# A change to a kernel

A Trainium2 kernel in raw Bass. Each change is traced through the code before it is run; then its result is given, and at the end why.

## The inputs

From the reference program:

~~~python
D_MODEL = 1024
BATCH = 1
SEQ = 512
DEPTH = 1
HEAD_DIM = 64
NSA_HEADS = D_MODEL // (2 * HEAD_DIM)
NSA_KV_GROUPS = max(1, NSA_HEADS // 4)
NSA_HPG = NSA_HEADS // NSA_KV_GROUPS
NSA_CMP_LEN = 32
NSA_CMP_STRIDE = 16
NSA_CMP_HID = 128
NSA_SEL_BLOCK = 64
NSA_SEL_TOP = 16
NSA_WINDOW = 512
NSA_Q_CHUNK = 64
MOBA_HEADS = D_MODEL // (2 * HEAD_DIM)
MOBA_BLOCK = 256
MOBA_TOP = 3
MOBA_Q_CHUNK = 32
N_EXPERTS = 32
TOP_K = 4
D_FF = 1024
SWIGLU_LIMIT = 7.0
SWIGLU_ALPHA = 1.702
MOE_BLOCK = 128
EPS = 1e-6
NEG = -1e30
FORCE_SCORE = 1e4
NSA_W = NSA_HEADS * HEAD_DIM
NSA_KV_W = NSA_KV_GROUPS * HEAD_DIM
MOBA_W = MOBA_HEADS * HEAD_DIM
MIX_W = NSA_W + MOBA_W
IN_WIDTHS = (NSA_W, NSA_KV_W, NSA_KV_W, NSA_KV_W, NSA_KV_W, NSA_KV_W, NSA_KV_W,
             3 * NSA_HEADS, MOBA_W, MOBA_W, MOBA_W)
IN_W = sum(IN_WIDTHS)
_gather_blocks = jax.vmap(jax.vmap(lambda blocks, idx: blocks[idx]))
MIX_WIDTH = D_MODEL
DA_HEADS = 4
DA_QK_DIM = 64
DA_V_DIM = 2 * DA_QK_DIM
def setup_inputs(seed=0):
    out = dict(first_inputs(seed))
    for name, value in second_inputs(seed + 1).items():
        if name != "x":
            out[name + "_2"] = value
    return out
def setup_inputs(seed=0):
    import zlib
    import numpy as np
    out = dict(_drawn_inputs(seed))
    spreads = {}
    factors = {'ada_b': 3.011,
     'ln1_g': 8.0,
     'ln2_g': 4.075,
     'nsa_q_gain': 8.0,
     'nsa_k_gain': 8.0,
     'nsa_cmp_pos': 3.671,
     'moba_q_gain': 8.0,
     'moba_k_gain': 8.0,
     'router_b': 4.09,
     'exp_b1': 8.0,
     'exp_b2': 8.0,
     'norm_w_2': 3.894,
     'q_norm_w_2': 8.0,
     'k_norm_w_2': 8.0,
     'lambda_q1_2': 8.0,
     'lambda_k1_2': 8.0,
     'lambda_q2_2': 5.86,
     'lambda_k2_2': 4.655,
     'subln_w_2': 8.0}
    for name, (base, spread) in spreads.items():
        noise = np.random.default_rng([zlib.crc32(name.encode()), seed]).standard_normal(out[name].shape)
        drawn = base * np.exp(spread * noise) if base else spread * noise
        out[name] = jnp.asarray(drawn.astype(out[name].dtype))
    for name, factor in factors.items():
        out[name] = (out[name] * factor).astype(out[name].dtype)
    return out
~~~

## The kernel

This version passes the check below. Parts that the changes do not touch are left out, as marked.

~~~python
from contextlib import ExitStack
import concourse.bass as bass
from concourse import mybir
F32 = mybir.dt.float32
I32 = mybir.dt.int32
U32 = mybir.dt.uint32
ALU = mybir.AluOpType
ACT = mybir.ActivationFunctionType
X = mybir.AxisListType.X
P = 128
S = 512
D = 1024
# ... lines 13 to 18 left out
CMP_N = 32
CMP_L, CMP_STRIDE = 32, 16
NEXP, TOPK, FF = 32, 4, 1024
CAP = 128
# ... lines 23 to 40 left out
    at, before = FIRST_SLOT, {}
    for name, part, n in plan:
        before[name, part] = at
# ... lines 44 to 46 left out
    after = [("w_in_2", i, 1) for i in range(14)] + [("w_out_2", i, 1) for i in range(4)]
    at = moe + SLOTS * NEXP
    for name, part, n in after:
        before[name, part] = at
# ... lines 51 to 53 left out
    quads = [4] + [4, 2, 3] * 3 + [3, 2, 3] * 7 + [2]
# ... lines 55 to 61 left out
def two_block_layer(nc, x, vec_rows_in, misc_in, ada_w, w_in, nsa_cmp_pos, nsa_cmp_w1, nsa_cmp_w2, w_out, router_w,
                    exp_w1, exp_b1, exp_w2, exp_b2, w_in_2, w_out_2, out):
    PLAN, AFTER, PLACE, MOE0 = chunk_plan()
    QUADS, RANK_AT = expert_places()
    ROWS_BY = [QUAD * sum(QUADS[:n]) for n in range(NEXP + 1)]
    PARTS_BY = [sum(QUADS[:n]) for n in range(NEXP + 1)]
    h2_dram = nc.dram_tensor("h2_rows", (S, D), F32, kind="Internal").ap()
    y_dram = nc.dram_tensor("expert_sums", (JUNK + CAP, D), F32, kind="Internal").ap()
    with ExitStack() as ctx:
# ... lines 71 to 74 left out
        bank = [ctx.enter_context(nc.psum_tensor(f"bank{i}", [P, 512], F32)) for i in range(8)]
        ring = sb("ring", [P, SLOTS, 8, SW])
        ringf = ring[:, :, :, :].rearrange("p s k c -> p (s k c)")
        resT = sb("resT", [P, ND, S])
# ... lines 79 to 85 left out
        mod = sb("mod", [P, 48])
# ... lines 87 to 136 left out
        xgT = [room(1024 + D * n, [ND, CAP]) for n in range(2)]
# ... lines 138 to 140 left out
        route = room(4608, [NT, NEXP, 4])
# ... lines 142 to 166 left out
        meta = sb("meta", [P, 4])
# ... lines 168 to 219 left out
        xt_t, xt_ok = sem("xt_t"), sem("xt_ok")
# ... lines 221 to 232 left out
        class BlockSignals:
            def __init__(self, n):
                self.hot, self.idx, self.meta, self.src, self.got, self.xt, self.xt_ok = (
                    sem(n + w) for w in ("hot", "idx", "meta", "src", "got", "xt", "xt_ok"))
                self.u, self.u_in, self.g, self.sig, self.act, self.at, self.at_ok = (
                    sem(n + w) for w in ("u", "u_in", "g", "sig", "act", "at", "at_ok"))
                self.rows, self.dst, self.y, self.y_ok, self.put, self.free = (
                    sem(n + w) for w in ("rows", "dst", "y", "y_ok", "put", "free"))
        main, over = BlockSignals("m_"), BlockSignals("o_")
# ... lines 242 to 250 left out
        b2_t, b2_ok = sem("b2_t"), sem("b2_ok")
# ... lines 252 to 277 left out
        def t_job(name, part, col, dst, g=None, scale=None):
            return dict(kind="T", name=name, part=part, col=col, dst=dst,
                        how="norm" if g is not None else "plain", g=g, scale=scale)
        def v_job(name, part, col, width, i0, dst, how="plain"):
            return dict(kind="V", name=name, part=part, col=col, width=width, i0=i0, dst=dst, how=how,
# ... lines 283 to 285 left out
        nsa_jobs += [dict(kind="G", how="sigmoid", dst=nsa_gate[:, :, :], name=None, g=None, scale=None)]
# ... lines 287 to 406 left out
        def act_project(act, link, jobs, after={}):
# ... lines 408 to 424 left out
        def dve_project(dve, link, jobs, after={}):
            for j in jobs:
                if j["how"] == "plain":
                    dve.wait_ge(z_done, j["at"] + 1)
                    if j["scale"] is not None:
                        ins = dve.tensor_scalar(j["dst"], job_z(j), j["scale"], None, ALU.mult)
                    else:
                        ins = dve.tensor_copy(j["dst"], job_z(j))
                else:
                    dve.wait_ge(z_r, j["r_at"] + 1)
                    if j["how"] == "norm":
                        g = gain[:, j["g"]:j["g"] + 1]
                        refine_root_of(dve, link, job_r(j), mean_bank(j)[:, :], 1.0, sq[j["norm_at"] % 2])
                        ins = dve.scalar_tensor_tensor(out=j["dst"], in0=job_z(j), scalar=g, in1=job_r(j),
                                                       op0=ALU.mult, op1=ALU.mult)
                    elif j["how"] == "silu":
                        ins = dve.tensor_tensor(j["dst"], job_z(j), job_r(j), ALU.mult)
                    else:
                        ins = dve.tensor_copy(j["dst"], job_r(j))
# ... lines 444 to 447 left out
        for br in range(2):
            for h in [0, 4, 1, 5, 2, 6, 3, 7]:
                half = HD * (h // 4)
                for i in range(NT):
                    nsa_steps.append(dict(
# ... lines 453 to 455 left out
                        over=nsa_gate[:, i, 3 * h + br + 1:3 * h + br + 2], dst=omix[:, i, HD * h:HD * h + HD], add=True))
        for h in range(HEADS):
            half = HD * (h % 2)
            for i in range(NT):
                moba_steps.append(dict(
# ... lines 461 to 463 left out
                    over=None, dst=omix[:, i, 512 + HD * h:512 + HD * h + HD], add=False))
        for h in range(4):
            for i in range(NT):
                da_steps.append(dict(
# ... lines 468 to 470 left out
                    bias=bias4[:, h, 384 - P * i:384 - P * i + S], dst=omix[:, i, P * h:P * h + P]))
# ... lines 472 to 554 left out
        def dve_attend(dve, link, steps, beside=False):
            def accumulate(st):
# ... lines 557 to 565 left out
                if st["add"]:
                    ins = dve.scalar_tensor_tensor(out=st["dst"], in0=bank[6 + n % 2][:, st["v0"]:st["v0"] + st["vw"]], scalar=c,
                                                   in1=st["dst"], op0=ALU.mult, op1=ALU.add)
                else:
                    ins = dve.tensor_scalar(st["dst"], bank[6 + n % 2][:, st["v0"]:st["v0"] + st["vw"]], c, None, ALU.mult)
# ... lines 571 to 634 left out
        def dve_da(dve, link):
# ... lines 636 to 645 left out
            def take(st):
                dve.wait_ge(o_done, st["at"] + 1)
                dve.tensor_copy(st["dst"], bank[6 + st["at"] % 2][:, 0:P]).then_inc(o_acc, 1)
# ... lines 649 to 662 left out
        def act_norm(act, link, r):
            for t in range(ND):
# ... lines 665 to 669 left out
                act.activation(sq[t % 2], resT[:, t, :], ACT.Square).then_inc(sq_ok, 1)
# ... lines 671 to 677 left out
        def dve_norm(dve, link, r, scale, done):
            dve.wait_ge(rstd_ok, r + 1)
            refine_root_of(dve, link, rr[0], bank[0][:, :], 1.0 / D, sq[0])
            for t in range(ND):
                dve.scalar_tensor_tensor(out=hT[:, t, :], in0=resT[:, t, :], scalar=scale[:, t:t + 1], in1=rr[0],
# ... lines 683 to 710 left out
        def result_rows(pe, t):
# ... lines 712 to 714 left out
            for i in range(NT):
                mm = pe.transpose(bank[5 + t % 2][:, P * i:P * i + P], resT[:, t, i * P:(i + 1) * P], ident[:, :])
# ... lines 717 to 721 left out
        def dve_out(dve, r, scale, res0):
            for n in range(ND):
                dve.wait_ge(out_t, ND * r + n + 1)
                if scale is None:
                    ins = dve.tensor_tensor(resT[:, n, :], bank[2 + n % 3][:, :], resT[:, n, :], ALU.add)
                else:
                    ins = dve.scalar_tensor_tensor(out=resT[:, n, :], in0=bank[2 + n % 3][:, :],
                                                   scalar=scale[:, n:n + 1], in1=resT[:, n, :], op0=ALU.mult, op1=ALU.add)
                ins.then_inc(res_ok, 1)
        B2_AT = range(10, 10 + ND)
        assert QUADS[-1] == 2
# ... lines 733 to 735 left out
        def _(sp):
            def rows(ap):
                return ap.rearrange("(k p) n -> p k n", p=P)
            def load(name, part, n, m):
# ... lines 740 to 754 left out
                dst = ring[:, slot(n), :, :]
                if name == "ada":
                    sp.dma_start(dst, rows(ada_w[0])[:, :, SW * part:SW * (part + 1)]).then_inc(landed[slot(n)], 16)
                elif name == "q_nsa":
                    for t in range(2):
                        for g in range(2):
                            c0 = HD * (2 * part + t + 4 * g)
                            sp.dma_start(dst[:, :, P * t + HD * g:P * t + HD * (g + 1)], rows(w_in[0])[:, :, c0:c0 + HD])\
                              .then_inc(landed[slot(n)] if (t, g) == (1, 1) else q_in, 16)
                elif name == "cmp_w1":
                    sp.dma_start(dst.rearrange("p k c -> p (k c)").rearrange("p (m h) -> p m h", h=P),
                                 nsa_cmp_w1[0, part].rearrange("(m q) h -> q m h", q=P)).then_inc(landed[slot(n)], 16)
                else:
# ... lines 768 to 771 left out
                    sp.dma_start(dst, rows(src[0])[:, :, c0:c0 + SW]).then_inc(landed[slot(n)], 16)
# ... lines 773 to 827 left out
        def _(pool):
# ... lines 829 to 858 left out
            for kv in range(2):
                pool.wait_ge(xt_ok, ND)
# ... lines 861 to 880 left out
            for n in range(NEXP):
                link(pool.memset(rank_at[:, n:n + 1], float(RANK_AT[n])))
                link(pool.memset(rows_at[:, n:n + 1], float(QUAD * QUADS[n])))
# ... lines 884 to 901 left out
            def put(sg, n, before, dst, quads):
                pool.wait_ge(sg.dst, n)
                for g in range(quads):
                    pool.wait_ge(sg.y_ok, before + (g + 1))
                    pool.sem_inc(waited_pool, 1)
                    pool.indirect_dma_start(y_quarters, bass.IndirectOffsetOnAxis(dst[:, g:g + 1], 0), ybuf[:, g, :],
# ... lines 908 to 914 left out
            fetch(main, 1, QUADS[0])
            pool.wait_ge(main.xt, 2)
            fetch(main, 2, QUADS[1])
            for n in range(NEXP + 1):
                if n + 2 < NEXP:
                    pool.wait_ge(main.xt, 2 * (n + 2))
                    fetch(main, n + 3, QUADS[n + 2])
                if 1 <= n < NEXP:
                    put(main, n, PARTS_BY[n - 1], dst_r[(n - 1) % 4], QUADS[n - 1])
# ... lines 924 to 937 left out
        def _(act):
# ... lines 939 to 952 left out
            for t in range(ND):
                act.wait_ge(xt_t, t + 1)
                act.activation(resT[:, t, :], bank[t % 4][:, :], ACT.Copy).then_inc(xt_ok, 1)
            act.dma_start(gate_w[:, :, :], w_in[0].rearrange("(k p) n -> p k n", p=P)[:, :, 1280:1304]).then_inc(gate_in, 16)
            act.wait_ge(consts, 10)
            act.wait_ge(xt_ok, ND)
# ... lines 959 to 961 left out
            act_shift(act, 0, mod[:, 0:8])
# ... lines 963 to 988 left out
            act_shift(act, 1, mod[:, 24:32])
# ... lines 990 to 1000 left out
            def rows_in(sg, n, to, quads):
                rows = QUAD * quads
                for a in range(2):
                    act.wait_ge(sg.xt, n + (a + 1))
                    act.activation(to[:, 4 * a:4 * a + 4, 0:rows],
                                   bank[6 + a][:, 0:4 * rows].rearrange("p (k q) -> p k q", k=4), ACT.Copy)\
                       .then_inc(sg.xt_ok, 1)
# ... lines 1008 to 1010 left out
            def hidden_in(sg, n, quads):
                for j in range(2):
                    act.wait_ge(sg.at, n + (j + 1))
                    act.activation(actT[:, j, 0:quads, :], bank[6 + j][:, 0:P * quads].rearrange("p (g t) -> p g t", t=P),
                                   ACT.Copy).then_inc(sg.at_ok, 1)
            def rows_done(sg, n, gate, quads):
                act.wait_ge(sg.dst, n)
                act.wait_ge(sg.y, n)
                for g in range(quads):
                    act.activation(ybuf[:, g, :], bank[4 + g // 2][:, SW * (g % 2):SW * (g % 2 + 1)], ACT.Copy,
                                   scale=gate[:, g, 2:3]).then_inc(sg.y_ok, 1)
            rows_in(main, 0, xgT[0], QUADS[0])
            for n in range(NEXP + 1):
                if n >= 1:
                    hidden_in(main, 2 * (n - 1), QUADS[n - 1])
                if n + 1 < NEXP:
                    rows_in(main, 2 * (n + 1), xgT[(n + 1) % 2], QUADS[n + 1])
                if n < NEXP:
                    gates_of(main, n + 1, QUADS[n])
                if n >= 1:
                    if n < NEXP:
                        if n >= 2:
                            act.wait_ge(main.free, n - 1)
                        rows_done(main, n, meta_r[(n - 1) % 4], QUADS[n - 1])
            act.wait_ge(main.dst, NEXP)
            act.wait_ge(main.y, NEXP)
            for g in range(QUADS[-1]):
# ... lines 1038 to 1042 left out
            with act.If(extra > 0):
                with act.Fori(0, extra) as o:
                    rows_in(over, o * 2, xgT[0], 4)
# ... lines 1046 to 1085 left out
        def _(pe):
# ... lines 1087 to 1114 left out
            for t in range(ND):
                if t >= 4:
                    pe.wait_ge(xt_ok, t - 3)
# ... lines 1118 to 1121 left out
            pe.wait_ge(xt_ok, ND)
# ... lines 1123 to 1140 left out
                    mm = pe.matmul(bank[6][:, P + HD * g:P + HD * g + HD], hid4[:, g, :, :].rearrange("p r n -> p (r n)"),
                                   cw2[:, 1, :], start=True, stop=True)
                mm.then_inc(c_pe, 1)
            def keys_turned():
                pe.wait_ge(c_dv, C_KN)
                pe.transpose(bank[5][:, 0:CMP_N], kc_n[:, :], ident[0:CMP_N, 0:CMP_N]).then_inc(c_pe, 1)
            def cmp_scores():
                pe.wait_ge(c_dv, C_KT)
                for g in range(2):
                    for n in range(4 * NT):
                        i, hh = n // 4, n % 4
                        mm = pe.matmul(bank[5 + g][:, CMP_N * n:CMP_N * (n + 1)],
                                       qkT[HD * g:HD * g + HD, hh, i * P:(i + 1) * P], kcT[HD * g:HD * g + HD, :],
                                       start=True, stop=True)
                    mm.then_inc(c_pe, 1)
            pe_project(pe, nsa_jobs, 0, {5: hidden_layer, 6: keys_values, 7: keys_turned, 8: cmp_scores})
            pe.wait_ge(z_free, nsa_jobs[-1]["at"] + 1)
            for g in range(2):
                pe.wait_ge(c_dv, C_P + g)
                for i in range(NT):
                    n = 4 * (NT * g + i)
                    mm = pe.transpose(bank[5 + g][:, P * i:P * i + P], cmp_s[:, n:n + 4, :].rearrange("p h n -> p (h n)"),
                                      ident[:, :])
                mm.then_inc(c_pe, 1)
            for g in range(2):
                pe.wait_ge(c_ac, 5 + g)
                for i in range(NT):
                    mm = pe.matmul(bank[CMP_BANK[i]][:, SW * g:SW * g + SW], cmp_pT[:, g, P * i:P * i + P],
                                   vc_diag[:, g, :], start=True, stop=True)
                    if g == 1:
                        mm.then_inc(c_pe, 1)
            pe_attend(pe, nsa_steps, lambda: pe.wait_ge(c_dv, C_O))
            pe.wait_ge(t_ok, O_NSA)
            pe.wait_ge(o_acc, O_NSA)
            pe_project(pe, moba_jobs,
                       after={moba_jobs[n]["at"]: lambda parts=parts: modulate(parts) for n, parts in MOD_AFTER.items()})
            pe.wait_ge(z_free, moba_jobs[-1]["at"] + 1)
            pe_attend(pe, moba_steps)
            pe.wait_ge(o_acc, O_MOBA)
            pe_out(pe, 0, "w_out", 0)
            pe_norm(pe, 1, [ND - 2, ND - 1])
            pe.wait_ge(rt_in, 16)
            for k in range(ND):
                pe.wait_ge(h_ok, ND + k + 1)
                mm = pe.matmul(bank[6][0:NEXP, :], rw[:, k, :], hT[:, k, :], start=(k == 0), stop=(k == ND - 1))
            mm.then_inc(r_pe, 1)
            pe.wait_ge(lgT_ok, 1)
            for i in range(NT):
                mm = pe.transpose(bank[7][:, NEXP * i:NEXP * (i + 1)], lgT[:, i * P:(i + 1) * P], ident[0:NEXP, 0:NEXP])
            mm.then_inc(r_pe, 1)
            for i in range(NT):
                for a in range(2):
                    if i >= 1:
                        pe.wait_ge(h2_ok, 2 * (i - 1) + a + 1)
                    for k in range(4):
                        mm = pe.transpose(bank[4 + a][:, P * k:P * k + P], hT[:, 4 * a + k, i * P:(i + 1) * P], ident[:, :])
                    mm.then_inc(h2_t, 1)
            pe.wait_ge(sel_ok, 1)
            for i in range(NT):
                for j in range(i + 1):
                    mm = pe.matmul(bank[7][:, NEXP * i:NEXP * (i + 1)], (before_tok if j == i else ones)[:, :],
                                   sel[:, j, :], start=(j == 0), stop=(j == i))
            for j in range(NT):
                mm = pe.matmul(bank[7][0:NEXP, NEXP * NT:NEXP * (NT + 1)], ones[:, 0:NEXP], sel[:, j, :],
                               start=(j == 0), stop=(j == NT - 1))
            for j in range(NT):
                mm = pe.matmul(bank[6][0:NEXP, 0:1], sel[:, j, :], ones[:, 0:1], start=(j == 0), stop=(j == NT - 1))
            mm.then_inc(r_pe, 1)
            def indices(sg, n, route_at, quads):
                rows = QUAD * quads
                pe.wait_ge(sg.hot, n)
                for i in range(NT):
                    mm = pe.matmul(bank[4][0:rows, 0:4], onehot[:, i, 0:rows], route_at[:, i, :], start=(i == 0),
                                   stop=(i == NT - 1))
                mm.then_inc(sg.idx, 1)
            def spread(sg, n, quads):
                rows = QUAD * quads
                pe.wait_ge(sg.meta, n)
                for g in range(quads):
# ... lines 1220 to 1240 stand in the diff
                    for g in range(quads):
                        for c in range(4):
                            mm = pe.matmul(bank[g][QUAD * c:QUAD * (c + 1), :].rearrange("p (h n) -> p h n", h=2),
                                           rowsT[:, k, QUAD * g:QUAD * (g + 1)], w[:, :, SW * c:SW * (c + 1)],
# ... lines 1245 to 1250 stand in the diff
                for q in range(4):
                    wait_slot(8 + q)
                    for j in range(2):
                        w = ring[:, 8 + q, 4 * j:4 * j + 4, :]
                        for g in range(quads):
                            for c in range(4):
                                mm = pe.matmul(bank[4 + g // 2][QUAD * c:QUAD * (c + 1), SW * (g % 2):SW * (g % 2 + 1)],
                                               actT[:, j, g, QUAD * q:QUAD * (q + 1)], w[:, c, :],
                                               start=(q == 0 and j == 0 and g % 2 == 0),
                                               stop=(q == 3 and j == 1 and (g % 2 == 1 or g == quads - 1)),
                                               skip_group_check=True)
                    if used and q < 3:
                        mm.then_inc(w2_used, 1)
                mm.then_inc(sg.y, 1)
            FILLS = [fill_of(MOE0 + s) for s in range(SLOTS)]
            pe.wait_ge(h2_ok, 2 * NT)
            indices(main, 1, route[:, :, 0, :], QUADS[0])
            pe.wait_ge(sel_ok, 2)
            for i in range(NT):
                pe.transpose(bank[2][0:NEXP, i * P:(i + 1) * P], gates[:, i, :], ident[:, :])
            for i in range(NT):
                mm = pe.transpose(bank[3][0:NEXP, i * P:(i + 1) * P], posm[:, i, :], ident[:, :])
            mm.then_inc(r_pe, 1)
            pe.wait_ge(gT_ok, 1)
            pe.wait_ge(turned_ok, 1)
            pe.wait_ge(perm_ok, 1)
            for i in range(NT):
                pe.matmul(bank[5][:, NEXP * i:NEXP * (i + 1)], gatesT[:, i * P:(i + 1) * P], perm[:, :], start=True,
                          stop=True)
            for i in range(NT):
                pe.matmul(bank[5][:, P + NEXP * i:P + NEXP * (i + 1)], posmT[:, i * P:(i + 1) * P], perm[:, :],
                          start=True, stop=True)
            pe.matmul(bank[5][:, 2 * P:2 * P + NEXP], ones[0:NEXP, :], perm_id[:, :], start=True, stop=True)
            pe.matmul(bank[5][:, 2 * P + NEXP:2 * P + 2 * NEXP], ones[0:NEXP, :], perm_n[:, :], start=True, stop=True)              .then_inc(r_pe, 1)
            turn_rows(main, 16, QUADS[0])
            pe.wait_ge(repl_ok, 1)
            spread(main, 1, QUADS[0])
            indices(main, 2, route[:, :, 1, :], QUADS[1])
# ... lines 1289 to 1324 stand in the diff
                    if n + 2 < NEXP:
                        pe.wait_ge(main.meta, n + 3)
                    pe.wait_ge(main.at_ok, 2 * n)
                    second_layer(main, QUADS[n - 1], wait_slot, True)
            pe.wait_ge(main.u_in, NEXP)
            pe.wait_ge(main.at_ok, 2 * NEXP)
            pe.wait_ge(hot_last_ok, 1)
            pe.wait_ge(y_last_ok, QUADS[-1])
            for j in range(2):
                for g in range(QUADS[-1]):
                    for c in range(4):
                        rows = slice(QUAD * c, QUAD * (c + 1))
                        mm = pe.matmul(bank[2 * c + j][:, :], y_last[rows, g, P * j:P * (j + 1)], hot_last[rows, g, :],
                                       start=(g == 0), stop=(g == QUADS[-1] - 1))
                mm.then_inc(last_t, 1)
            pe.wait_ge(last_ok, ND)
            pe.wait_ge(r_dv, 1)
            extra = pe.value_load(extra_i[0:1, 0:1], min_val=0, max_val=31)
            with pe.If(extra > 0):
                with pe.Fori(0, extra) as o:
                    indices(over, o + 1, route_o, 4)
                    spread(over, o + 1, 4)
                    turn_rows(over, o * 16 + 16, 4)
                    pe.wait_ge(over.xt_ok, o * 2 + 2)
                    pe.wait_ge(over_in, o * (16 * SLOTS) + 16 * SLOTS)
                    first_layer(over, xgT[0], 4, lambda s: None, False)
                    turn_hidden(over, o + 1, 4)
                    pe.wait_ge(over.at_ok, o * 2 + 2)
                    pe.wait_ge(over.dst, o + 1)
                    second_layer(over, 4, lambda s: None, False)
                    pe.wait_ge(over.y_ok, o * 4 + 4)
            pe.matmul(bank[2][:, 510:512], ident[:, :], ident[:, 0:2], start=True, stop=True).then_inc(over_done, 1)
            for i in range(NT):
                pe.wait_ge(y_in[i], 16)
                for t in range(ND):
                    mm = pe.transpose(bank[t][:, i * P:(i + 1) * P], y_rows[i][:, P * t:P * (t + 1)], ident[:, :])
                mm.then_inc(y_used, 1)
            pe.wait_ge(res_ok, ND + 1)
            pe_norm(pe, 2)
            pe_project(pe, da_jobs, 2 * ND)
            pe.wait_ge(z_free, da_jobs[-1]["at"] + 1)
            pe_da(pe)
            pe.wait_ge(o_acc, O_DA)
            pe_project(pe, ret_jobs)
            pe.wait_ge(z_free, ret_jobs[-1]["at"] + 1)
            def ret_values(h):
                for i in range(NT):
                    for kt in range(NT):
                        if i == 0:
                            pe.wait_ge(rt_d, 4 * h + kt + 1)
                        if kt == 0 and h >= 1:
                            pe.wait_ge(rt_rd, 4 * (h - 1) + i + 1)
                        mm = pe.matmul(bank[4 + i][:, 0:P], ret_s[h % 2][:, kt, i * P:(i + 1) * P],
                                       vtok[:, kt, P * h:P * (h + 1)], start=(kt == 0), stop=(kt == NT - 1))
                    mm.then_inc(rt_pv, 1)
            for h in range(4):
                half = HD * (h % 2)
                for kt in range(NT):
                    if h >= 1:
                        pe.wait_ge(rt_d, 4 * (h - 1) + kt + 1)
                    pe.matmul(bank[kt][:, :], qkT[half:half + HD, 2 + h // 2, kt * P:(kt + 1) * P],
                              qkT[half:half + HD, h // 2, :], start=True, stop=True).then_inc(rt_s, 1)
                if h >= 1:
                    ret_values(h - 1)
            ret_values(3)
            pe.wait_ge(rt_m, 4)
            pe_out(pe, 1, "w_out_2", 2 * ND)
            for t in (ND - 2, ND - 1):
                result_rows(pe, t)
        @block.vector
        def _(dve):
            count = [0]
            def link(ins):
                count[0] += 1
                ins.then_inc(dv, 1)
                dve.wait_ge(dv, count[0])
            def bc(ap, shape):
                return ap.to_broadcast(shape)
            dve.wait_ge(vec_t, 1)
            g2 = bank[0][:, 80:86].rearrange("p (a b) -> p a b", b=2)
# ... lines 1405 to 1420 left out
            link(dve.tensor_tensor(mod[:, 0:16], bank[5][:, 0:16], vecs[:, 0:16], ALU.add))
            dve.scalar_tensor_tensor(out=a1, in0=mod[:, 8:16], scalar=1.0, in1=vecs[:, 48:56],
# ... lines 1423 to 1425 left out
            def lay_out():
                dve.wait_ge(turned, 4 * 16)
                for kv in range(2):
                    for r in range(2):
                        for g in range(2):
# ... lines 1431 to 1433 left out
                            dst = cmp_in[kv][lanes, :, CMP_N * g:CMP_N * g + CMP_N - 1]
                            dve.tensor_copy(dst[:, 0:8, :], z[:, :, 0:CMP_N - 1])
                            dve.tensor_copy(dst[:, 8:16, :], z[:, :, 1:CMP_N])
# ... lines 1437 to 1518 left out
            link(dve.tensor_tensor(mod[:, 16:48], bank[5][:, 16:48], vecs[:, 16:48], ALU.add))
            dve.scalar_tensor_tensor(out=a2, in0=mod[:, 32:40], scalar=1.0, in1=vecs[:, 56:64],
# ... lines 1521 to 1523 left out
            dve_out(dve, 0, mod[:, 16:24], 0)
# ... lines 1525 to 1562 left out
            dve.tensor_scalar(route[:, :, :, 0], tb, -float(S), None, ALU.add)
            dve.tensor_copy(route[:, :, :, 1], tb)
            dve.tensor_copy(route[:, :, 0:1, 2], gates[:, :, 0:1])
            link(dve.memset(route[:, :, :, 3], 1.0))
            dve.wait_ge(r_pe, 3)
            link(dve.scalar_tensor_tensor(out=posm, in0=bank[7][:, 0:NT * NEXP].rearrange("p (i e) -> p i e", e=NEXP),
                                          scalar=1.0, in1=sel, op0=ALU.add, op1=ALU.mult))
            dve.tensor_scalar(posm, posm, -1.0, None, ALU.add).then_inc(pos_ok, 1)
            dve.wait_ge(pos_ok, 1)
            def settle(sg, ins):
                if sg is main:
                    link(ins)
                else:
                    dve.drain()
            def who(sg, base, at, rows):
                dve.tensor_tensor(onehot[:, :, 0:rows], bc(base.unsqueeze(1), [P, NT, rows]), bc(at, [P, NT, rows]),
                                  ALU.is_equal).then_inc(sg.hot, 1)
            def who_at(n):
                rows = QUAD * QUADS[n]
                who(main, iota_c[:, 0:rows], posp[:, :, n:n + 1], rows)
            def sources(sg, n, rows):
                dve.wait_ge(sg.idx, n)
                dve.tensor_copy(meta[0:rows, :], bank[4][0:rows, 0:4]).then_inc(sg.meta, 1)
                dve.wait_ge(sg.meta, n)
                if sg is main and n >= 2:
                    dve.wait_ge(main.got, 16 * (n - 1))
                dve.tensor_scalar(src_i[0:rows, :], meta[0:rows, 0:1], float(S), None, ALU.add).then_inc(sg.src, 1)
            def targets(sg, n, to, dst, quads):
                dve.wait_ge(sg.rows, n)
                settle(sg, dve.tensor_copy(to[:, 0:quads, :], bank[4][:, 16:16 + 4 * quads].rearrange("p (g c) -> p g c", c=4)))
                settle(sg, dve.tensor_tensor(dst_f[:, 0:quads], to[:, 0:quads, 3], slot_row[:, 0:quads], ALU.mult))
                settle(sg, dve.scalar_tensor_tensor(out=dst_f[:, 0:quads], in0=to[:, 0:quads, 1], scalar=4.0,
                                                    in1=dst_f[:, 0:quads], op0=ALU.mult, op1=ALU.subtract))
                dve.tensor_tensor(dst[:, 0:quads], dst_f[:, 0:quads], slot_base[:, 0:quads], ALU.add).then_inc(sg.dst, 1)
            def biases(sg, e):
                settle(sg, dve.tensor_copy(b1_one.unsqueeze(2), b1T[:, :, bass.ds(e, 1)]))
                settle(sg, dve.transpose(b1_rows.rearrange("p (k q) -> p k q", q=QUAD),
                                         bc(b1_one.unsqueeze(2), [P, 16, QUAD])))
            def swiglu(sg, n, quads):
                for g in range(quads):
                    ins = dve.tensor_tensor(u_in[:, g, :], bank[g][:, :], b1_rows, ALU.add)
                ins.then_inc(sg.u_in, 1)
                dve.wait_ge(sg.u_in, n)
                dve.tensor_scalar(g_t[:, 0:quads, :], u_in[:, 0:quads, 0:SW], LIMIT, None, ALU.min).then_inc(sg.g, 1)
                settle(sg, dve.tensor_scalar(l_t[:, 0:quads, :], u_in[:, 0:quads, SW:2 * SW], LIMIT, -LIMIT, ALU.min, ALU.max))
                dve.wait_ge(sg.g, n)
                settle(sg, dve.scalar_tensor_tensor(out=l_t[:, 0:quads, :], in0=l_t[:, 0:quads, :], scalar=1.0,
                                                    in1=g_t[:, 0:quads, :], op0=ALU.add, op1=ALU.mult))
                dve.wait_ge(sg.sig, n)
                if sg is main and n >= 2:
                    dve.wait_ge(main.at, 2 * (n - 1))
                dve.tensor_tensor(act_t[:, 0:quads, :], l_t[:, 0:quads, :], s_t[:, 0:quads, :], ALU.mult)\
                   .then_inc(sg.act, 1)
            who(main, iota_c[:, 0:QUAD * QUADS[0]], posm[:, :, 0:1], QUAD * QUADS[0])
            dve.tensor_copy(cnt_col[:, :], bank[6][0:NEXP, 0:1])
            dve.scalar_tensor_tensor(out=key_row[:, :], in0=bank[7][0:NEXP, NEXP * NT:NEXP * (NT + 1)], scalar=float(NEXP),
                                     in1=tie_row[:, :], op0=ALU.mult, op1=ALU.add)
            link(dve.scalar_tensor_tensor(out=key_col[:, :], in0=bank[6][0:NEXP, 0:1], scalar=float(NEXP),
                                          in1=tie_col[:, :], op0=ALU.mult, op1=ALU.add))
            link(dve.tensor_scalar(key_row[:, :], key_row[:, :], key_col[:, 0:1], None, ALU.is_gt))
            link(dve.tensor_reduce(rank_col[:, :], key_row[:, :], X, ALU.add))
            link(dve.tensor_scalar(perm[:, :], rank_at[:, :], rank_col[:, 0:1], None, ALU.is_equal))
            dve.tensor_scalar(perm_id[:, :], perm[:, :], tok_id[0:NEXP, 0:1], None, ALU.mult)
            dve.tensor_scalar(perm_n[:, :], perm[:, :], cnt_col[:, 0:1], None, ALU.mult).then_inc(perm_ok, 1)
            sources(main, 1, QUAD * QUADS[0])
            dve.wait_ge(r_pe, 4)
            dve.tensor_copy(gatesT, bank[2][0:NEXP, :]).then_inc(gT_ok, 1)
            dve.wait_ge(r_pe, 5)
            dve.tensor_copy(order_i[0:1, :], bank[5][0:1, 2 * P:2 * P + NEXP]).then_inc(order_ok, 1)
            link(dve.tensor_copy(posp[:, :, :], bank[5][:, P:2 * P].rearrange("p (i e) -> p i e", e=NEXP)))
            dve.tensor_copy(route[:, :, 1:NEXP, 2],
                            bank[5][:, 0:P].rearrange("p (i e) -> p i e", e=NEXP)[:, :, 1:NEXP])
            who_at(1)
            dve.tensor_copy(order_f[:, :], bank[5][:, 2 * P:2 * P + NEXP])
            link(dve.tensor_tensor(cnt[:, 0, :], bank[5][:, 2 * P + NEXP:2 * P + 2 * NEXP], rows_at[:, :], ALU.subtract))
            link(dve.tensor_scalar(cnt[:, 1, :], cnt[:, 0, :], 0.0, None, ALU.is_gt))
            for m in range(1, 4):
                link(dve.scalar_tensor_tensor(out=cnt[:, 1, :], in0=cnt[:, 0, :], scalar=float(CAP * m), in1=cnt[:, 1, :],
                                              op0=ALU.is_gt, op1=ALU.add))
            link(dve.tensor_tensor_scan(cnt[:, 2, :], ones[:, 0:NEXP], cnt[:, 1, :], 0.0, ALU.mult, ALU.add))
            dve.memset(o_cell[:, 0:1], 0.0)
            dve.tensor_copy(extra_i[0:1, 0:1], cnt[0:1, 2, NEXP - 1:NEXP]).then_inc(r_dv, 1)
            dve.wait_ge(main.idx, 2)
            targets(main, 1, meta_r[0], dst_r[0], QUADS[0])
            sources(main, 2, QUAD * QUADS[1])
            who_at(2)
# ... lines 1649 to 1659 stand in the diff
                    e = dve.value_load(order_i[0:1, n:n + 1], min_val=0, max_val=NEXP - 1)
                biases(main, e)
                if n + 2 < NEXP:
                    dve.wait_ge(main.idx, n + 3)
                if n + 1 < NEXP:
                    targets(main, n + 2, meta_r[(n + 1) % 4], dst_r[(n + 1) % 4], QUADS[n + 1])
                if n + 2 < NEXP:
# ... lines 1667 to 1672 stand in the diff
            for g in range(QUADS[-1]):
                for i in range(NT):
                    ins = dve.tensor_scalar(hot_last[:, g, P * i:P * (i + 1)], iota_c[:, :], float(P * i), to_last[:, g, 1:2],
                                            ALU.add, ALU.is_equal)
            ins.then_inc(hot_last_ok, 1)
            dve.wait_ge(b2_ok, ND)
            for j in range(2):
                dve.wait_ge(last_t, j + 1)
                for t in range(j, ND, 2):
                    dve.scalar_tensor_tensor(out=resT[:, t, :], in0=bank[t][:, :], scalar=mod[:, 40 + t:41 + t],
                                             in1=resT[:, t, :], op0=ALU.mult, op1=ALU.add).then_inc(last_ok, 1)
            dve.wait_ge(last_ok, ND)
            dve.wait_ge(main.free, NEXP - 1)
            extra = dve.value_load(extra_i[0:1, 0:1], min_val=0, max_val=31)
            with dve.If(extra > 0):
                with dve.Fori(0, extra) as o:
                    dve.wait_ge(over.free, o + 1)
                    dve.tensor_scalar(cnt[:, 3, :], cnt[:, 2, :], o_cell[:, 0:1], None, ALU.is_le)
                    dve.drain()
                    dve.tensor_reduce(o_cell[:, 1:2], cnt[:, 3, :], X, ALU.add)
                    dve.tensor_tensor(cnt[:, 3, :], cnt[:, 3, :], cnt[:, 1, :], ALU.mult)
                    dve.drain()
                    dve.tensor_reduce(o_cell[:, 2:3], cnt[:, 3, :], X, ALU.add)
                    dve.drain()
                    dve.tensor_tensor(o_cell[:, 3:4], o_cell[:, 0:1], o_cell[:, 2:3], ALU.subtract)
                    dve.drain()
                    dve.tensor_scalar(o_cell[:, 3:4], o_cell[:, 3:4], float(CAP), None, ALU.mult)
                    dve.tensor_scalar(cnt[:, 3, :], iota_c[:, 0:NEXP], o_cell[:, 1:2], None, ALU.is_equal)
                    dve.drain()
                    dve.tensor_tensor(cnt[:, 0, :], cnt[:, 3, :], rows_at[:, :], ALU.mult)
                    dve.tensor_tensor(cnt[:, 3, :], cnt[:, 3, :], order_f[:, :], ALU.mult)
                    dve.drain()
                    dve.tensor_reduce(o_cell[:, 2:3], cnt[:, 0, :], X, ALU.add)
                    dve.tensor_reduce(order_c[:, :], cnt[:, 3, :], X, ALU.add)
                    dve.drain()
                    dve.tensor_tensor(o_cell[:, 3:4], o_cell[:, 3:4], o_cell[:, 2:3], ALU.add)
                    dve.tensor_copy(pos_i[0:1, 0:1], o_cell[0:1, 1:2])
                    dve.tensor_copy(exp_i[0:1, 0:1], order_c[0:1, :])
                    dve.drain()
                    dve.tensor_scalar(iota_b[:, :], iota_c[:, :], o_cell[:, 3:4], None, ALU.add)
                    dve.tensor_scalar(o_cell[:, 0:1], o_cell[:, 0:1], 1.0, None, ALU.add).then_inc(exp_ok, 1)
                    dve.wait_ge(exp_ok, o + 1)
                    dve.sem_inc(waited_dve, 1)
                    at = dve.value_load(pos_i[0:1, 0:1], min_val=0, max_val=NEXP - 1)
                    of = dve.value_load(exp_i[0:1, 0:1], min_val=0, max_val=NEXP - 1)
                    biases(over, of)
                    dve.tensor_copy(route_o[:, :, :], route[:, :, bass.ds(at, 1), :].rearrange("p i e c -> p i (e c)"))
                    dve.drain()
                    for i in range(NT):
                        ins = dve.tensor_scalar(onehot[:, i, :], iota_b[:, :], posp[:, i, bass.ds(at, 1)], None,
                                                ALU.is_equal)
                    ins.then_inc(over.hot, 1)
                    sources(over, o + 1, CAP)
                    targets(over, o + 1, meta_r[0], dst_r[0], 4)
                    dve.wait_ge(over_in, o * (16 * SLOTS) + 16 * SLOTS)
                    dve.wait_ge(over.u, o + 1)
                    swiglu(over, o + 1, 4)
            dve.wait_ge(y_used, NT)
            for t in range(ND):
                dve.scalar_tensor_tensor(out=resT[:, t, :], in0=bank[t][:, :], scalar=mod[:, 40 + t:41 + t],
                                         in1=resT[:, t, :], op0=ALU.mult, op1=ALU.add).then_inc(res_ok, 1)
            dve.wait_ge(lam_in, 16)
            for m in range(2):
                dve.tensor_tensor_reduce(out=lam_rows[:, 2 * m, :], in0=lam_rows[:, 2 * m, :], in1=lam_rows[:, 2 * m + 1, :],
                                         scale=1.0, scalar=0.0, op0=ALU.mult, op1=ALU.add, accum_out=lam[:, m:m + 1])
            dve.tensor_scalar(subln, subln, 1.0 - LAMBDA_INIT, None, ALU.mult)
            link(dve.tensor_copy(lgam[:, 0, :], ret_decays))
            link(dve.tensor_scalar(lgam[:, 1, :], lgam[:, 0, :], -1.0, None, ALU.mult))
            dve.tensor_tensor(lgam[:, 1, :], lgam[:, 0, :], lgam[:, 1, :], ALU.max).then_inc(g_dv, 1)
            dve.wait_ge(g_ac, 2)
            link(dve.tensor_scalar(lam[:, 4:5], lam[:, 2:3], lam[:, 3:4], LAMBDA_INIT, ALU.subtract, ALU.add))
            dve.tensor_scalar(lam[:, 5:6], lam[:, 4:5], -1.0, None, ALU.mult)
            link(dve.tensor_scalar(lgam[:, 3, :], lgam[:, 2, :], 1.0, None, ALU.add))
            dve.tensor_scalar(lgam[:, 5, :], lgam[:, 3, :], 1.0, None, ALU.is_equal)
            link(dve.tensor_scalar(lgam[:, 3, :], lgam[:, 3, :], -1.0, 1e-30, ALU.add, ALU.max))
            link(dve.reciprocal(lgam[:, 3, :], lgam[:, 3, :]))
            link(dve.tensor_tensor(lgam[:, 3, :], lgam[:, 2, :], lgam[:, 3, :], ALU.mult))
            link(dve.tensor_tensor(lgam[:, 3, :], lgam[:, 3, :], lgam[:, 4, :], ALU.mult))
            link(dve.tensor_tensor(lgam[:, 5, :], lgam[:, 5, :], lgam[:, 2, :], ALU.mult))
# ... lines 1752 to 1834 left out
~~~

## The check

Each version is built for the chip and then run in the instruction-level simulator with its race detector on. The run must end, and the outputs must be finite and agree with the reference within bounds. A version can fail by a data race, a semaphore race, a deadlock, NaN or inf, wrong values, a read of memory that it has not written, or a refusal by the build. The simulator fills memory that was never written with NaN and refuses most reads of bytes that still belong to an earlier tile.

## Change 1, to the kernel above

~~~diff
--- before.py
+++ after.py
@@ -1220,21 +1220,21 @@
                     mm = pe.matmul(bank[4][:, 16 + 4 * g:20 + 4 * g], repl[0:rows, g, :], meta[0:rows, :], start=True,
                                    stop=True)
                 mm.then_inc(sg.rows, 1)
-            def turn_rows(sg, n, quads):
+            def turn_rows(sg, n, quads, halves=range(2)):
                 rows = QUAD * quads
                 pe.wait_ge(sg.got, n)
-                for a in range(2):
+                for a in halves:
                     for k in range(4):
                         mm = pe.transpose(bank[6 + a][:, rows * k:rows * (k + 1)],
                                           xg[0:rows, P * (4 * a + k):P * (4 * a + k + 1)], ident[0:rows, 0:rows])
                     mm.then_inc(sg.xt, 1)
-            def turn_hidden(sg, n, quads):
+            def turn_hidden(sg, n, quads, halves=range(2)):
                 pe.wait_ge(sg.act, n)
-                for j in range(2):
+                for j in halves:
                     for g in range(quads):
                         mm = pe.transpose(bank[6 + j][:, P * g:P * (g + 1)], act_t[:, g, :].rearrange("p (n j) -> p j n", j=2)[:, j, :], ident[:, :])
                     mm.then_inc(sg.at, 1)
-            def first_layer(sg, rowsT, quads, wait_slot, used):
+            def first_layer(sg, rowsT, quads, wait_slot, used, between=lambda k: None):
                 for k in range(ND):
                     wait_slot(k)
                     w = ring[:, k, :, :].rearrange("p a b -> p (a b)").rearrange("p (h n) -> p h n", h=2)
@@ -1245,6 +1245,7 @@
                                            start=(k == 0), stop=(k == ND - 1))
                     if used:
                         mm.then_inc(w1_used, 1)
+                    between(k)
                 if not used:
                     mm.then_inc(sg.u, 1)
             def second_layer(sg, quads, wait_slot, used):
@@ -1289,36 +1290,43 @@
             for n in range(NEXP + 1):
                 def wait_slot(s):
                     pe.wait_ge(landed[s], 16 * ((n if s < 8 else n - 1) + FILLS[s]))
+                def between(k):
+                    if k == 2 and n - 1 in B2_AT:
+                        pe.wait_ge(b2_ok, n - B2_AT[0])
+                    if n >= 2 and k in (1, 2):
+                        turn_hidden(main, n, QUADS[n - 1], [k - 1])
+                    if n == 1 and k in (5, 6):
+                        turn_hidden(main, n, QUADS[n - 1], [k - 5])
+                    if k == 3:
+                        if n >= 2:
+                            pe.wait_ge(main.y_ok, PARTS_BY[n - 1])
+                        if n + 1 < NEXP:
+                            if n == 0:
+                                pe.wait_ge(main.dst, 1)
+                                pe.wait_ge(main.meta, 2)
+                            spread(main, n + 2, QUADS[n + 1])
+                    if k == 4 and n + 2 < NEXP:
+                        indices(main, n + 3, route[:, :, n + 2, :], QUADS[n + 2])
+                    if k in (5, 6) and n + 1 < NEXP and n != 1:
+                        if n >= 2:
+                            pe.wait_ge(main.at_ok, 2 * n)
+                        turn_rows(main, 16 * (n + 2), QUADS[n + 1], [k - 5])
                 if n < NEXP:
                     pe.wait_ge(main.xt_ok, 2 * (n + 1))
-                if n >= 2:
-                    turn_hidden(main, n, QUADS[n - 1])
-                if n < NEXP:
                     if n >= 1:
                         pe.wait_ge(main.u_in, n)
-                    first_layer(main, xgT[n % 2], QUADS[n], wait_slot, True)
+                    first_layer(main, xgT[n % 2], QUADS[n], wait_slot, True, between)
+                else:
+                    turn_hidden(main, n, QUADS[n - 1])
+                    pe.wait_ge(main.y_ok, PARTS_BY[n - 1])
                 if n == 1:
-                    turn_hidden(main, 1, QUADS[0])
-                if n >= 2:
-                    pe.wait_ge(main.y_ok, PARTS_BY[n - 1])
+                    pe.wait_ge(main.at_ok, 2 * n)
+                    turn_rows(main, 16 * (n + 2), QUADS[n + 1])
                 if n in B2_AT:
                     t = n - B2_AT[0]
-                    pe.wait_ge(main.at_ok, 2 * n)
+                    pe.wait_ge(main.xt_ok, 2 * (n + 2))
                     pe.matmul(bank[7][:, :], b2_keep[:, P * t:P * (t + 1)], gatesT, start=True, stop=True)\
                       .then_inc(b2_t, 1)
-                if n + 1 < NEXP:
-                    if n == 0:
-                        pe.wait_ge(main.dst, 1)
-                        pe.wait_ge(main.meta, 2)
-                    spread(main, n + 2, QUADS[n + 1])
-                if n + 2 < NEXP:
-                    indices(main, n + 3, route[:, :, n + 2, :], QUADS[n + 2])
-                if n + 1 < NEXP:
-                    if n >= 1:
-                        pe.wait_ge(main.at_ok, 2 * n)
-                    if n in B2_AT:
-                        pe.wait_ge(b2_ok, n - B2_AT[0] + 1)
-                    turn_rows(main, 16 * (n + 2), QUADS[n + 1])
                 if n >= 1:
                     if n + 1 < NEXP:
                         pe.wait_ge(main.dst, n + 2)
@@ -1649,11 +1657,6 @@
             dve.wait_ge(b1_in, 64)
             link(dve.transpose(b1T.rearrange("p k e -> p (k e)"), b1_rows))
             for n in range(NEXP):
-                if n in B2_AT:
-                    t = n - B2_AT[0]
-                    dve.wait_ge(b2_t, t + 1)
-                    dve.scalar_tensor_tensor(out=resT[:, t, :], in0=bank[7][:, :], scalar=mod[:, 40 + t:41 + t],
-                                             in1=resT[:, t, :], op0=ALU.mult, op1=ALU.add).then_inc(b2_ok, 1)
                 if n == 0:
                     e = 0
                 else:
@@ -1667,6 +1670,11 @@
                     sources(main, n + 3, QUAD * QUADS[n + 2])
                 if n + 3 < NEXP:
                     who_at(n + 3)
+                if n in B2_AT:
+                    t = n - B2_AT[0]
+                    dve.wait_ge(b2_t, t + 1)
+                    dve.scalar_tensor_tensor(out=resT[:, t, :], in0=bank[7][:, :], scalar=mod[:, 40 + t:41 + t],
+                                             in1=resT[:, t, :], op0=ALU.mult, op1=ALU.add).then_inc(b2_ok, 1)
                 dve.wait_ge(w1_used, 8 * (n + 1))
                 swiglu(main, n + 1, QUADS[n])
             to_last = meta_r[(NEXP - 1) % 4]
~~~

### Trace

1. Hunks in order.
- `turn_rows` and `turn_hidden` gain `halves`. They write banks 6 and 7, read `xg` and `act_t`, and increment `xt` and `at` once per half.
- `first_layer` gains `between(k)`, called after each k while the groups in banks 0 to 3 are open.
- The PE expert loop moves `turn_hidden`, the `y_ok` wait, `spread` (bank 4, columns 16 up), `indices` (bank 4, columns 0 to 3) and `turn_rows` inside that layer. The b2 matmul (bank 7) moves after `turn_rows` with a wait on `xt_ok` 2(n+2), and the `b2_ok` wait moves into the next trip.
- The DVE b2 read of bank 7 and its update of `resT` move from the head of trip n to just before the `w1_used` wait.

2. Open accumulation groups. Do `start=True` matmuls or transposes in the middle of the layer disturb the partial sums? The layer writes `bank[g]`, g at most 3; the inserted work writes banks 4, 6 and 7. The Trainium skill's PSUM page gives the zero region as one bank times the written quadrants, so banks 0 to 3 keep their bits. `second_layer` opens its groups in banks 4 and 5 only after `first_layer` returns, and nothing is inserted in it. Closed by bank numbers.

3. Trip n=0. Entry waits `xt_ok` 2.
- k=3: `dst` 1 and `meta` 2 come from DVE code ahead of its loop, which needs `idx` 2 and `rows` 1, both issued by PE before its loop. `spread(main, 2)` follows.
- k=4: `indices(main, 3)` waits `hot` 3. The increments are `who`, `who_at(1)`, `who_at(2)`, all before the DVE loop.
- k=5,6: `turn_rows` waits `got` 32. Pool's second fetch follows `xt` 2, made by the early `turn_rows`. Banks 6 and 7 were emptied at `xt_ok` 2. `xt` reaches 4.

ACT trip 0 then copies into `xgT[1]` while PE reads `xgT[0]`: 1024-word rooms starting at 1024 and 2048, disjoint.

4. Trip n=1. Entry waits `xt_ok` 4 and `u_in` 1. k=3 has no `y_ok` wait; is bank 4 still being read by DVE? `spread(main, 3)` waits `meta` 3, incremented by the copy in `sources(main, 3)`. That copy follows `targets(main, 2)` in DVE order, whose bank 4 read was linked. k=4: `hot` 4 is from `who_at(3)` in DVE trip 0, ahead of `swiglu(1)`.
At k=5,6, `turn_hidden(main, 1)` needs `act` 1. DVE trip 0 gives it after `w1_used` 8 and `sig` 1; the sigmoid is in ACT trip 0 after `rows_in` with `xt` 4, met in step 3. After the layer `at_ok` 2 protects banks 6 and 7 before `turn_rows(main, 48)`. ACT trip 1 takes the hidden halves first and the rows second, in the same order.

5. Middle trip, n=5. k=1,2: `turn_hidden(5)` waits `act` 5 (DVE trip 4). Banks 6 and 7 last held rows, read before `xt_ok` 12 at entry. k=3: `y_ok` PARTS_BY[4] means ACT `rows_done(4)` has finished with banks 4 and 5; it waits `y` 4, issued in PE trip 4, so no cycle. Then `spread(7)`, then `indices(8)` with `hot` 8 from DVE trip 4.
Could PE write bank 4 for `indices(8)` while DVE reads it for `targets(7)`? DVE first executes `dve.wait_ge(main.idx, n + 3)`, here 8, so it reads after both. It overwrites `meta` and `onehot` only after that wait, hence after `spread(7)` and `indices(8)` read them. `second_layer` waits `dst` 7 and `meta` 8 before writing bank 4.

6. k=5,6 of the same trip: `at_ok` 10, then `got` 112. Is the gather blocked by anything later on PE? Fetch 7 is in Pool trip 4, after `xt` 12 from PE trip 4. Its source indices come from `sources(7)` in DVE trip 4. The printed `put(3)` ahead of it needs `y_ok` of expert 3. The inner lines of `fetch` and the end of `put` are left out and untouched. ACT reaches `hidden_in` for 5 after `rows_done(4)`, which needs `free` 3, `dst` 4 and `y` 4, all earlier work. `rows_in` then writes `xgT[0]` while PE reads `xgT[1]`; the last reader of `xgT[0]` was the layer of trip 4, ahead of the transposes that ACT waits for. The PSUM page says MATMULs complete in program order.

7. Single tiles under the early transposes. `act_t` is rewritten in `swiglu(6)` after `at` 10, which both halves of trip 5 supply. `actT` is rewritten by ACT after `at` of trip 5, whose transposes sit behind `second_layer` of trip 4 on PE. `meta_r` slot (n+1)%4 was last used by expert n-2; DVE rewrites it after `rows` n+2, behind `y_ok` of expert n-1. Closed.

8. b2, n=10. Does dropping `at_ok` expose bank 7? PE waits `xt_ok` 24, the second copy of `rows_in(main, 22, ...)`; ACT did the hidden copies before it, so both reads of bank 7 are over. The matmul raises `b2_t` to 1. DVE trip 10 waits for it after `who_at(13)` and before `swiglu(11)`. Can this close a cycle? `xt_ok` 24 depends on ACT up to `rows_in` of trip 10, which follows `gates_of` for 10 (DVE trip 9) and not for 11. PE's k=4 index work precedes the b2 matmul, so DVE gets past `idx` 13. No cycle.

9. The next writer of bank 7 is trip 11, k=2: `pe.wait_ge(b2_ok, n - B2_AT[0])`, value 1, executes before the half with j=1. At k=1 only bank 6 is written. For n=18 the value is 8, matching the eight increments. ACT's next read of bank 7 follows that half's `at`, so it cannot meet the DVE read. The b2 update changes `resT` on DVE alone; the final `b2_ok` ND wait remains.

10. Last trips. n=30: `spread(32)` at k=3, no `indices`; DVE trip 30 skips the `idx` wait and reads bank 4 after `rows` 32. Does PE write bank 4 meanwhile? Its next write is `second_layer`, behind `dst` 32. `turn_rows(512)` gives `xt` 64. n=31: `xt_ok` 64 and `u_in` 31, halves at k=1,2, `y_ok` PARTS_BY[30], no spread or rows, then `at_ok` 62 before the second layer. n=32: the else branch turns hidden 32 after `act` 32; banks 6 and 7 are free by `at_ok` 62. `y_ok` PARTS_BY[31] comes from ACT trip 31, whose `y` 31 was issued in PE trip 31.

11. Names and the overflow path. `between` reads n while the trip is current, so late binding is harmless. The overflow calls use defaults: both halves and a `between` that does nothing. `w1_used` still increments eight times per trip on the layer's own matmul, before `between(k)`, so SP's slot reuse is unchanged.

12. Nothing found fails. The riskiest new access is the early write of bank 7 by `turn_hidden` in trips 11 to 18, against the delayed DVE read; `pe.wait_ge(b2_ok, n - B2_AT[0])` closes it. The bank 4 writes inside the layer are closed by `y_ok`, `meta` and the DVE wait on `idx`. The remaining doubt lies in the lines left out. The forecast is a pass.

Verdict before the run: it passes the check (chance of passing: 88 in 100).

### Result

The version passed the check. It also gave the right result on a Trainium2 chip.

## Why change 1 passed

A near version deadlocked:

~~~text
DeadlockException: Deadlock detected!
simulate(): machine quiescent with 10 timeline(s) still parked — deadlock:
  Core 0: ACT waits for PE, PE waits for ACT.
  The program has branches, so an instruction said to be still to come may never run.
  Core 0: ACT is stuck at I-4705 (Activation, kernel.py:1014): m_at (Sem181) is 0 and must be >= 1. PE I-7880 (Matmult, kernel.py:1235) would add 1, but comes 4 instructions after I-7876, where PE is stuck; 63 more instructions would add to it.
[cut]
~~~

From that version to this one:

~~~diff
--- before.py
+++ after.py
@@ -1296,4 +1296,6 @@
                     if n >= 2 and k in (1, 2):
                         turn_hidden(main, n, QUADS[n - 1], [k - 1])
+                    if n == 1 and k in (5, 6):
+                        turn_hidden(main, n, QUADS[n - 1], [k - 5])
                     if k == 3:
                         if n >= 2:
@@ -1306,5 +1308,5 @@
                     if k == 4 and n + 2 < NEXP:
                         indices(main, n + 3, route[:, :, n + 2, :], QUADS[n + 2])
-                    if k in (5, 6) and n + 1 < NEXP:
+                    if k in (5, 6) and n + 1 < NEXP and n != 1:
                         if n >= 2:
                             pe.wait_ge(main.at_ok, 2 * n)
@@ -1319,6 +1321,6 @@
                     pe.wait_ge(main.y_ok, PARTS_BY[n - 1])
                 if n == 1:
-                    pe.wait_ge(main.xt_ok, 2 * (n + 2))
-                    turn_hidden(main, 1, QUADS[0])
+                    pe.wait_ge(main.at_ok, 2 * n)
+                    turn_rows(main, 16 * (n + 2), QUADS[n + 1])
                 if n in B2_AT:
                     t = n - B2_AT[0]
~~~

The place most easily broken is expert trip n=1, where PE and ACT must use banks 6 and 7 in the same order. ACT's trip 1 runs `hidden_in(main, 2 * (n - 1), QUADS[n - 1])`, which waits `at` 1, before `rows_in(main, 2 * (n + 1), ...)`, which waits `xt` 5 and 6.

The passing version issues `turn_hidden` at k=5 and 6 for n=1. It keeps `turn_rows` out of the layer with `n != 1`, and runs `turn_rows(main, 48, ...)` after the layer, behind `pe.wait_ge(main.at_ok, 2 * n)`, value 2. Hidden comes first on both engines.

The near version turned the rows at k=5 and 6, then waited `pe.wait_ge(main.xt_ok, 2 * (n + 2))`, value 6, ahead of `turn_hidden(main, 1, QUADS[0])`. ACT adds that `xt_ok` only after `at` 1 and 2, which PE had yet to give. The message agrees: ACT is stuck in `hidden_in` with `m_at` at 0, and PE I-7880, which would add 1, comes 4 instructions after I-7876, where PE is stuck. PE's own wait is cut from the message. It is likely `xt_ok`, since "PE waits for ACT".

The rule comes from the code: a wait must not depend on an increment that the other engine makes only after work placed behind that wait.

The trace in hindsight. The forecast was right. Steps 3 and 4 decided it: they run trips 0 and 1 and note that "ACT trip 1 takes the hidden halves first and the rows second, in the same order", with `at_ok` 2 before `turn_rows(main, 48)`. That is the order the near version reversed. Step 12 ranks bank 7 in trips 11 to 18 as riskiest; no run shown tests the loss of that `b2_ok` wait. The simulator pass settles the doubt about left-out lines, such as the inside of `fetch` and the end of `put`, for the checker. The separate chip run gave the right result. Step 11 rested on left-out SP lines for slot reuse.

To carry over. When PE work that shares PSUM banks is moved inside another layer, run the first trips by hand and check that each engine's waits and increments for hidden halves and rows come in the order the consuming engine takes them, with special care for a trip that has its own branch.
